# A change to a kernel

A Trainium2 kernel in Tile. Each change is traced through the code before it is run; then its result is given, and at the end why.

## The inputs

From the reference program:

~~~python
D_MODEL = 1024
BATCH = 1
SEQ = 256
DEPTH = 2
MLA_HEADS = 8
MLA_Q_LORA = 256
MLA_KV_LORA = 128
MLA_NOPE = 64
MLA_ROPE = 32
MLA_V = 64
MLA_WIDTH = MLA_HEADS * MLA_V
DIFF_HEADS = 4
DIFF_HEAD_DIM = 64
DIFF_WIDTH = DIFF_HEADS * 2 * DIFF_HEAD_DIM
DIFF_ROT = DIFF_HEAD_DIM // 4
ROPE_THETA = 500000.0
Q_BLOCK = 128
DEEPNORM_ALPHA = (2 * DEPTH) ** 0.25
DEEPNORM_BETA = (8 * DEPTH) ** -0.25
LN_EPS = 1e-5
RMS_EPS = 1e-6
IN_SPLITS = (MLA_Q_LORA, MLA_KV_LORA, MLA_ROPE, MLA_WIDTH,
             DIFF_WIDTH, DIFF_WIDTH, DIFF_WIDTH, DIFF_WIDTH, 2 * D_MODEL)
IN_COLS = sum(IN_SPLITS)
GRID_W = 64
CTX_LEN = 256
N_MIXERS = 2
N_HEADS = 16
N_KV_HEADS = 4
HEAD_DIM = 64
GROUP = N_HEADS // N_KV_HEADS
Q_WIDTH = N_HEADS * HEAD_DIM
KV_WIDTH = N_KV_HEADS * HEAD_DIM
WINDOW = 128
BLOCK = 128
SPAN = BLOCK + 2 * WINDOW
ROPE_BASE = 10000.0
AXIS_DIM = HEAD_DIM // 2
FOURIER_GROUPS = 4
FOURIER_GROUP_CH = D_MODEL // FOURIER_GROUPS
D_FF = 2816
N_MOD = 9
NEG_INF = -1e30
def setup_inputs(seed=0):
    out = dict(first_inputs(seed))
    for name, value in second_inputs(seed + 1).items():
        if name != "x":
            out[name + "_2"] = value
    return out
def setup_inputs(seed=0):
    import zlib
    import numpy as np
    out = dict(_drawn_inputs(seed))
    spreads = {}
    factors = {'g_q': 8.0,
     'w_q_up': 3.138,
     'g_kv': 8.0,
     'w_kv_up': 2.707,
     'diff_lambda': 3.002,
     'g_diff': 8.0,
     'w_branch_a': 2.687,
     'b_merge': 8.0,
     'mod_b_2': 4.091,
     'attn_bqkv_2': 8.0,
     'attn_sink_2': 8.0}
    for name, (base, spread) in spreads.items():
        noise = np.random.default_rng([zlib.crc32(name.encode()), seed]).standard_normal(out[name].shape)
        drawn = base * np.exp(spread * noise) if base else spread * noise
        out[name] = __import__('jax').numpy.asarray(drawn.astype(out[name].dtype))
    for name, factor in factors.items():
        out[name] = (out[name] * factor).astype(out[name].dtype)
    return out
~~~

## The kernel

This version passes the check below. Parts that the changes do not touch are left out, as marked.

~~~python
import math
from contextlib import ExitStack
import numpy as np
import concourse.bass as bass
import concourse.tile as tile
from concourse import mybir
from concourse._compat import with_exitstack
from concourse.masks import make_identity
F32 = mybir.dt.float32
F32R = mybir.dt.float32r
BF16 = mybir.dt.bfloat16
AF = mybir.ActivationFunctionType
ALU = mybir.AluOpType
AX = mybir.AxisListType
D, S, DEPTH = 1024, 256, 2
KD = D // 128
D_FF = 2816
KF = D_FF // 128
ALPHA = (2.0 * DEPTH) ** 0.25
MLA_SCALE = 1.0 / math.sqrt(96)
LAM_INIT = [0.8 - 0.6 * math.exp(-0.3 * l) for l in range(DEPTH)]
PAIRS = [((2 * g) * 4 + i, (2 * g + 1) * 4 + i) for g in range(2) for i in range(4)]
COL = {}
def _col(name, n):
    COL[name] = (sum(w for _, w in COL.values()), n)
for _l in range(DEPTH):
    _col(f"g_q{_l}", 2)
    _col(f"g_kv{_l}", 1)
    _col(f"g_diff{_l}", 1)
    _col(f"b_merge{_l}", 16)
# ... lines 31 to 39 left out
NC = sum(w for _, w in COL.values())
NHL = 4
NRAW = 5
class Net:
    def __init__(self, ctx, tc, d, stop=None):
        self.ctx, self.tc, self.nc, self.d, self.stop = ctx, tc, tc.nc, d, stop
        pool = lambda name, **k: ctx.enter_context(tc.tile_pool(name=name, **k))
        self.const = pool("const", bufs=1)
        self.wp = pool("wp", bufs=1)
        self.big = pool("big", bufs=1)
        self.tmp = pool("tmp", bufs=1)
        self.ps = pool("ps", bufs=1, space=bass.MemoryType.PSUM)
# ... lines 52 to 57 left out
    def A(self, shape, dtype, name):
        return self.big.tile(shape, dtype, tag="A", bufs=15, name=name)
    def t1(self, shape=(128, 256), dtype=F32, name="t1"):
        return self.tmp.tile(list(shape), dtype, tag="t1", bufs=6, name=name)
    def t2(self, shape=(128, 512), dtype=F32, name="t2"):
        return self.tmp.tile(list(shape), dtype, tag="t2", bufs=4, name=name)
    def small(self, n, name="sm"):
        return self.tmp.tile([128, n], F32, tag="sm", bufs=12, name=name, padded_shape=[128, 8])
    def mm(self, shape, name="mmps"):
        return self.ps.tile(shape, F32, tag="mm", bufs=4, name=name)
    def tr(self, shape, name="trps"):
        return self.ps.tile(shape, F32, tag="tr", bufs=2, name=name)
    def o(self, shape, name="ops"):
        return self.ps.tile(shape, F32, tag="o", bufs=2, name=name)
    def col(self, name, j=0, n=1):
        o, w = COL[name]
        return self.cols[:, o + j:o + j + n]
    def piece(self, src, parts=1, ahead=False):
        nc, n = self.nc, src.shape[-1]
        raw = self.wp.tile([128, 1024], F32, tag="raw", bufs=NRAW, name="raw")
# ... lines 78 to 80 left out
        else:
            hi = self.wp.tile([128, 1024], F32R, tag="hi", bufs=NHL, name="hi")
            lo = self.wp.tile([128, 1024], F32R, tag="lo", bufs=NHL, name="lo")
        for i in range(parts):
            c = slice(i * n // parts, (i + 1) * n // parts)
            nc.sync.dma_start(out=raw[:, c], in_=src[:, c])
            nc.scalar.activation(hi[:, c], raw[:, c], AF.Copy)
            nc.vector.tensor_tensor(lo[:, c], raw[:, c], hi[:, c], op=ALU.subtract)
        self.bg()
        return hi, lo
    def after(self, i):
        return self.tc.issue_after(i.ins)
    def mm3(self, out, w, x, start, stop):
        (wh, wl), (xh, xl) = w, x
        mm = self.nc.tensor.matmul
        mm(out, wh, xh, start=start, stop=False)
        mm(out, wh, xl, start=False, stop=False)
        self.last_mm = mm(out, wl, xh, start=False, stop=stop)
    def split(self, hi, lo, src, lo_eng=None):
        self.nc.scalar.activation(hi, src, AF.Copy)
        (lo_eng or self.nc.vector).tensor_tensor(lo, src, hi, op=ALU.subtract)
    def bg(self):
        self.bg_acc += self.bg_rate
        while self.bg_acc >= 1.0:
            self.bg_acc -= 1.0
            self.bg_step()
    def bg_step(self):
        while self.bgq:
            try:
                next(self.bgq[0])
                return
            except StopIteration:
                self.bgq.pop(0)
    def bg_until(self, key):
        while key not in self.mods_done:
            self.bg_step()
    def mod_task(self, l, r, half, vecs):
        nc = self.nc
        accs = [self.tmp.tile([128, 512], F32, tag="acc", bufs=2, name="acc") for _ in vecs]
        for kc in range(4):
            raw = self.wp.tile([128, 1024], F32, tag="raw", bufs=NRAW, name="mraw")
            nc.sync.dma_start(out=raw, in_=self.d["mod_w"][l, r, half, kc])
            for k2 in range(2):
                k = 2 * kc + k2
                w = raw[:, k2 * 512:(k2 + 1) * 512]
                for v, acc in zip(vecs, accs):
                    s = self.silu_c[:, v * KD + k:v * KD + k + 1]
                    if k == 0:
                        nc.vector.tensor_scalar(acc, w, s, None, op0=ALU.mult)
                    else:
                        nc.vector.scalar_tensor_tensor(acc, w, s, acc, op0=ALU.mult, op1=ALU.add)
            if kc < 3:
                yield
        pend = []
        for v, acc in zip(vecs, accs):
            parts = []
            for i in range(3):
                p = self.tmp.tile([128, 512], BF16, tag="modp", bufs=3, name="modp")
                if i < 2:
                    nc.scalar.activation(p, acc, AF.Copy)
                if i == 0:
                    nc.vector.tensor_tensor(acc, acc, p, op=ALU.subtract)
                elif i == 2:
                    nc.vector.tensor_tensor(p, acc, parts[1], op=ALU.subtract)
                parts.append(p)
            yield
            ps = self.tr([128, 4], name="modps")
            for jb in range(4):
                for i, p in enumerate(parts):
                    nc.tensor.matmul(ps[:, jb:jb + 1], p[:, jb * 128:(jb + 1) * 128], self.ones_bf,
                                     start=(i == 0), stop=(i == 2))
            c0 = r * KD + half * 4
            nc.vector.tensor_tensor(self.mod[l, v][:, c0:c0 + 4], ps, self.col(f"modb{l}", c0, 4), op=ALU.add)
        if half == 1:
            self.mods_done.add((l, r))
        yield
    def modcol(self, l, v, r, j=0, n=KD):
        return self.mod[l, v][:, r * KD + j:r * KD + j + n]
    def ln_new(self, zc, early=None):
        st = dict(zc=zc, early=early)
        for nm in ("C", "S1", "S2"):
            st[nm] = self.tmp.tile([128, 256], F32, tag="lnp", bufs=6, name="ln" + nm)
        return st
    def ln_block(self, st, j, ps, ax, gate):
        nc, zc = self.nc, st["zc"]
        if j == 1:
            with self.after(self.last_mm):
                cs = self.col_sums([[st["z0"]]], 1.0 / 128)
                cb = self.tr([128, 256], name="c_bc")
                self.bcast(cb, cs)
            nc.scalar.activation(st["C"], cb, AF.Copy)
            nc.vector.tensor_tensor(zc[:, 0], st["z0"], st["C"], op=ALU.subtract)
            nc.scalar.activation(st["S2"], zc[:, 0], AF.Square)
            nc.gpsimd.tensor_copy(st["S1"], zc[:, 0])
            if st.get("early"):
                self.early_block(st["early"], 0, zc[:, 0])
        comb = (lambda out, a: nc.vector.scalar_tensor_tensor(out, ps, gate, a, op0=ALU.mult, op1=ALU.add)) \
            if gate is not None else (lambda out, a: nc.vector.tensor_tensor(out, ps, a, op=ALU.add))
        z = zc[:, j]
        if j == 0:
            z0 = self.t1(name="z0")
            comb(z0, ax)
            st["z0"] = z0
            return
        else:
            axc = self.t1(name="axc")
            nc.gpsimd.tensor_tensor(axc, ax, st["C"], op=ALU.subtract)
            comb(z, axc)
        if st.get("early"):
            self.early_block(st["early"], j, z)
        if j == KD - 1:
            sq = self.t1(name="sq")
            nc.scalar.activation(sq, z, AF.Square)
            st["sq"] = sq
        else:
            sq = self.t1(name="sq")
            nc.scalar.activation(sq, z, AF.Square)
            nc.gpsimd.tensor_tensor(st["S1"], st["S1"], z, op=ALU.add)
            nc.gpsimd.tensor_tensor(st["S2"], st["S2"], sq, op=ALU.add)
    def col_sums(self, rows, scale):
        nc, n = self.nc, len(rows)
        sp = self.tr([n, 256], name="sum_ps")
        flat = [(i, t, j == 0 and i == 0, j == len(r) - 1 and i == n - 1) for i, r in enumerate(rows) for j, t in enumerate(r)]
        for i, t, first, last in flat:
            nc.tensor.matmul(sp, self.sel[:, 2 * i:2 * i + 2][:, :n] if n == 2 else self.sel[:, 0:1], t,
                             start=first, stop=last)
        sb = self.t1((128, 256), name="sum_sb")
        nc.scalar.activation(sb[0:n], sp, AF.Copy, scale=scale)
        tp = self.tr([128, 2, n], name="sum_tp")
        for t in range(2):
            nc.tensor.transpose(tp[:, t], sb[0:n, t * 128:(t + 1) * 128], self.ident[0:n, 0:n])
        sm = self.small(2 * n)
        nc.vector.tensor_copy(sm.rearrange("p (s t) -> p t s", s=n), tp)
        return sm
    def bcast(self, ps, cols):
        for t in range(2):
            self.nc.tensor.transpose(ps[:, t * 128:(t + 1) * 128],
                                     cols[:, t:t + 1].to_broadcast([128, 128]), self.ident)
    def rstd(self, out, mean_sq, eps, n):
        nc = self.nc
        v = self.small(n, "v")
        nc.vector.tensor_scalar(v, mean_sq, 1.0, eps, op0=ALU.mult, op1=ALU.add)
        nc.gpsimd.tensor_tensor(out, v, self.neg_half[:, :n], op=ALU.pow)
    def ln_stats(self, st):
        nc, zc = self.nc, st["zc"]
        sm = self.col_sums([[st["S1"], zc[:, KD - 1]], [st["S2"], st["sq"]]], 1.0 / D)
        db = self.tr([128, 256], name="d_bc")
        self.bcast(db, sm[:, 0:2])
        nd, r = [self.tmp.tile([128, 256], F32, tag="lnp", bufs=6, name=nm) for nm in ("lnD", "lnR")]
        nc.scalar.activation(nd, db, AF.Copy, scale=-1.0)
        m2 = self.small(2)
        nc.vector.tensor_tensor(m2, sm[:, 0:2], sm[:, 0:2], op=ALU.mult)
        var = self.small(2)
        nc.vector.tensor_tensor(var, sm[:, 2:4], m2, op=ALU.subtract)
        rs = self.small(2)
        self.rstd(rs, var, 1e-5, 2)
        rb = self.tr([128, 256], name="r_bc")
        self.bcast(rb, rs)
        nc.scalar.activation(r, rb, AF.Copy)
        st["nd"], st["r"] = nd, r
    def ln_apply(self, st, js, outs):
        nc, zc = self.nc, st["zc"]
        for j in js:
            nc.vector.tensor_tensor(zc[:, j], zc[:, j], st["nd"], op=ALU.add)
            nc.vector.tensor_tensor(zc[:, j], zc[:, j], st["r"], op=ALU.mult)
            outs(j, zc[:, j])
    def ln_finish(self, st, outs):
        self.ln_stats(st)
        self.ln_apply(st, range(KD), outs)
    def affine_hl(self, hi, lo, n, a, b):
        nc = self.nc
        nc.scalar.activation(hi, n, AF.Identity, scale=a, bias=b)
        h = self.t1(name="h32")
        nc.scalar.activation(h, n, AF.Identity, scale=a, bias=b)
        nc.vector.tensor_tensor(lo, h, hi, op=ALU.subtract)
    def early_new(self, ab):
        nc = self.nc
        ts = [self.A([128, 2, 3, 258], F32R, "early") for _ in range(3)]
        abk = ab.rearrange("p (i k) -> p k i", i=2)
        for q, t in enumerate(ts):
            n = 3 if q < 2 else 2
            src = abk[:, 3 * q:3 * q + n]
            nc.scalar.activation(t[:, 0, :n, 256:258], src, AF.Copy)
            nc.vector.tensor_tensor(t[:, 1, :n, 256:258], src, t[:, 0, :n, 256:258], op=ALU.subtract)
        return dict(ab=ab, g=lambda i, k: ts[k // 3][:, i, k % 3])
    def early_block(self, ea, j, z):
        nc, a = self.nc, ea["ab"][:, j:j + 1]
        hi, lo = ea["g"](0, j)[:, :256], ea["g"](1, j)[:, :256]
        h = self.t1(name="g32")
        nc.scalar.activation(hi, z, AF.Copy, scale=a)
        nc.vector.tensor_scalar(h, z, a, None, op0=ALU.mult)
        nc.vector.tensor_tensor(lo, h, hi, op=ALU.subtract)
    def early_fix(self, st, ps):
        nc, m = self.nc, ps.shape[0]
        w = self.small(2, "aw")[0:m]
        nc.vector.tensor_copy(w, ps[:, 256:258])
        t = self.t1(name="fix")[0:m]
        nc.vector.scalar_tensor_tensor(t, st["nd"][0:m], w[:, 0:1], ps[:, :256], op0=ALU.mult, op1=ALU.add)
        nc.vector.tensor_tensor(t, t, st["r"][0:m], op=ALU.mult)
        return t, w[:, 1:2]
    def mod_affine(self, g, b, l, v, rshift, name):
        nc = self.nc
        ab = self.const.tile([128, 2 * KD], F32, name="ab_" + name)
        nc.vector.scalar_tensor_tensor(ab[:, :KD], self.modcol(l, v, rshift + 1), 1.0, g, op0=ALU.add, op1=ALU.mult)
        nc.vector.scalar_tensor_tensor(ab[:, KD:], self.modcol(l, v, rshift + 1), 1.0, b, op0=ALU.add, op1=ALU.mult)
        nc.vector.tensor_tensor(ab[:, KD:], ab[:, KD:], self.modcol(l, v, rshift), op=ALU.add)
        return ab
    def scaled(self, g, n, s, name):
        t = self.const.tile([128, n], F32, name=name)
        self.nc.vector.tensor_scalar(t, g, s, None, op0=ALU.mult)
        return t
    def setup(self):
        nc, d, const = self.nc, self.d, self.const
        self.cols = const.tile([128, NC], F32, name="cols")
        nc.sync.dma_start(out=self.cols, in_=d["cols"])
        self.tab1 = const.tile([128, 3, 256], F32, tag="tab", name="tab1")
        nc.sync.dma_start(out=self.tab1, in_=d["tab1"])
        self.ident = const.tile([128, 128], F32, name="ident")
        make_identity(nc, self.ident)
        self.ident_bf = const.tile([128, 128], BF16, name="ident_bf")
        nc.vector.tensor_copy(self.ident_bf, self.ident)
        for nm, val, n, dt in (("neg_half", -0.5, 8, F32), ("ones_bf", 1.0, 1, BF16)):
            t = const.tile([128, n], dt, name=nm)
            nc.vector.memset(t, val)
            setattr(self, nm, t)
        self.sel = const.tile([128, 4], F32, name="sel")
        nc.vector.memset(self.sel, 0.0)
        nc.vector.memset(self.sel[:, 0:4:3], 1.0)
        self.nlam = [self.lam(l) for l in range(DEPTH)]
        self.silu_c = const.tile([128, 2 * KD], F32, name="silu_c")
        with self.after(self.lam_exp):
            nc.scalar.activation(self.silu_c, self.col("c", 0, 2 * KD), AF.Silu)
        self.mod = {}
        for l, v in ((0, 0), (0, 1), (1, 0)):
            self.mod[l, v] = const.tile([128, (5 if v else 9) * KD], F32, name=f"mod{l}{v}")
        self.mods_done = set()
        for l in range(2):
            for r in range(9):
                for half in range(2):
                    self.bgq.append(self.mod_task(l, r, half, [0, 1] if l == 0 and r < 5 else [0]))
    def proj_block(self, w, xhl, out):
        wh, wl = w
        m = out.shape[0]
        for k in range(KD):
            self.mm3(out, (wh[:, k * m:(k + 1) * m], wl[:, k * m:(k + 1) * m]), xhl(k), k == 0, k == KD - 1)
    def lam(self, l):
        nc = self.nc
        lp = self.t2((128, 4, 64), name="lp")
        nc.sync.dma_start(out=lp, in_=self.d["lam"][l].partition_broadcast(128))
        pr = self.t1((128, 2, 64), name="lpr")
        nc.vector.tensor_tensor(pr, lp[:, 0:4:2, :], lp[:, 1:4:2, :], op=ALU.mult)
        s = self.small(2, "lams")
        nc.vector.reduce_sum(s, pr, axis=AX.X)
        e = self.small(2, "lame")
        self.lam_exp = nc.scalar.activation(e, s, AF.Exp)
        nl = self.const.tile([128, 1], F32, name=f"neglam{l}")
        nc.vector.scalar_tensor_tensor(nl, e[:, 1:2], -LAM_INIT[l], e[:, 0:1], op0=ALU.add, op1=ALU.subtract)
        return nl
    def rms(self, src_list, sq_list, gcols, scale, eps, name):
        nc = self.nc
        sp = self.col_sums([sq_list], scale)
        r = self.small(2)
        self.rstd(r, sp, eps, 2)
        yield
        rb = self.tr([128, 256], name="rms_bc")
        self.bcast(rb, r)
        outs = []
        for i, src in enumerate(src_list):
            h = self.t1(name="rmsn")
            nc.vector.scalar_tensor_tensor(h, src, gcols[:, i:i + 1], rb, op0=ALU.mult, op1=ALU.mult)
            outs.append(h)
        yield outs
    def block1(self, l, src, ln_next):
# ... lines 354 to 356 left out
        W = d["w_in"][l]
        tab = self.tab1
        cos_m, sin_m = tab[:, 2], tab[:, 2]
        nlam = self.nlam[l]
        gdiff = self.scaled(self.col(f"g_diff{l}"), 1, 1.0 - LAM_INIT[l], f"gdiff{l}")
        self.bg_rate = 0.0
        st = src.get("st")
        raw = []
        if st is None:
            for i in range(4):
                w = src["first"].pop(0) if src["first"] else self.piece(W[i] if i < 3 else d["w_kr"][l])
                ps = self.mm([128, 256])
                self.proj_block(w, xhl, ps[0:64] if i == 3 else ps)
                raw.append((ps, None))
        else:
            self.ln_stats(st)
            ex = lambda k: [st["early"]["g"](i, k) for i in range(2)]
            pss = []
            for i in range(4):
                ps = self.mm([128, 258])
                ps = ps[0:64] if i == 3 else ps
                self.proj_block(st["ahead"][i], ex, ps)
                pss.append(ps)
                if i == 1:
                    self.ln_apply(st, range(0, 3), src["outs"])
                    raw.append(self.early_fix(st, pss[0]))
            self.ln_apply(st, range(3, KD), src["outs"])
            raw += [self.early_fix(st, ps) for ps in pss[1:]]
        def biased(out, i, func=AF.Identity):
            ps, b = raw[i]
            if b is None:
                nc.scalar.activation(out, ps, AF.Copy if func == AF.Identity else func)
            else:
                nc.scalar.activation(out, ps, func, bias=b)
        cq, cqsq = [], []
        for i in range(2):
            t, q = self.t1(name="cq"), self.t1(name="cqsq")
            biased(t, i)
            biased(q, i, AF.Square)
            cq.append(t), cqsq.append(q)
        rms_q = self.rms(cq, cqsq, self.col(f"g_q{l}", 0, 2), 1.0 / 256, 1e-6, "cq")
        next(rms_q)
        cqhl = self.t2((128, 2, 256), F32R, name="cqh"), self.t2((128, 2, 256), F32R, name="cql")
        ckv, ckvsq = self.t1(name="ckv"), self.t1(name="ckvsq")
        biased(ckv, 2)
        biased(ckvsq, 2, AF.Square)
        rms_kv = self.rms([ckv], [ckvsq], self.col(f"g_kv{l}"), 1.0 / 128, 1e-6, "ckv")
        next(rms_kv)
        kvhl = self.t2((128, 2, 256), F32R, name="kvhl")
        kvh, kvl = kvhl[:, 0], kvhl[:, 1]
        def low_rank():
            for i, t in enumerate(next(rms_q)):
                self.split(cqhl[0][:, i], cqhl[1][:, i], t)
            self.split(kvh, kvl, next(rms_kv)[0])
        if st is None:
            krr = raw[3][0]
        else:
            krr = self.t1(name="krr")
            biased(krr[0:64], 3)
        kr, kr2 = self.t1(name="kr"), self.t1(name="kr2")
        nc.vector.tensor_tensor(kr[0:32], krr[0:32], cos_m[0:32], op=ALU.mult)
        nc.vector.tensor_tensor(kr2[0:32], krr[32:64], sin_m[32:64], op=ALU.mult)
        nc.vector.tensor_tensor(kr[0:32], kr[0:32], kr2[0:32], op=ALU.add)
        krh = self.t1(dtype=F32R, name="krh")
        nc.scalar.activation(krh[0:32], kr[0:32], AF.Copy)
        nc.vector.tensor_tensor(kr[0:32], kr[0:32], krh[0:32], op=ALU.subtract)
        ka = [self.A([128, 8, 256], F32R, nm) for nm in ("kah", "kal")]
        self.bg_rate = self.rates["gate"]
        sg = self.A([128, 2, 4, 256], F32, "sg")
        qa = [self.A([128, 8, 256], F32R, nm) for nm in ("qah", "qal")]
        va = [self.A([128, 2, 4, 3, 64], F32R, nm) for nm in ("vah", "val")]
        for v in va:
            nc.gpsimd.memset(v[:, :, :, 1, :].bitcast(F32), 0.0)
        wq, wkv = [], []
        def branch_gate(g, j):
            ps = self.mm([128, 256])
            self.proj_block(self.piece(W[3 + 4 * g + j]), xhl, ps)
            nc.scalar.activation(sg[:, g, j], ps, AF.Silu)
        def q_up(hp, h2):
            if h2 == 0:
                wq.append(self.piece(d["w_q_up"][l, hp]))
            wh, wl = wq[hp]
            ps = self.mm([128, 2, 256])
            for i in range(2):
                hh = h2 * 2 + i
                for k in range(2):
                    cs = slice((k * 4 + hh) * 128, (k * 4 + hh + 1) * 128)
                    self.mm3(ps[:, i], (wh[:, cs], wl[:, cs]), (cqhl[0][:, k], cqhl[1][:, k]), k == 0, k == 1)
            q32, r2 = self.t2((128, 2, 256), name="q32"), self.t2((128, 2, 256), name="q32b")
            nc.scalar.activation(q32[0:64], ps[0:64], AF.Copy)
            both = lambda t: t.rearrange("p (o c) -> p o c", o=1).to_broadcast([32, 2, 256])
            nc.vector.tensor_tensor(q32[64:96], ps[64:96], both(cos_m[64:96]), op=ALU.mult)
            nc.vector.tensor_tensor(r2[64:96], ps[96:128], both(sin_m[96:128]), op=ALU.mult)
            nc.vector.tensor_tensor(q32[64:96], q32[64:96], r2[64:96], op=ALU.add)
            hs = slice(hp * 4 + h2 * 2, hp * 4 + h2 * 2 + 2)
            self.split(qa[0][0:96, hs], qa[1][0:96, hs], q32[0:96])
        def k_up(h2):
            if not wkv:
                wkv.append(self.piece(d["w_kv_up"][l]))
            wh, wl = wkv[0]
            ps = self.mm([128, 2, 256])
            for i in range(2):
                cs = slice((h2 * 2 + i) * 64, (h2 * 2 + i + 1) * 64)
                self.mm3(ps[0:64, i], (wh[:, cs], wl[:, cs]), (kvh, kvl), True, True)
            hs = slice(h2 * 2, h2 * 2 + 2)
            for i, k in enumerate((krh.bitcast(F32), kr)):
                nc.scalar.activation(ka[i][64:96, hs], k[0:32].rearrange("p (o c) -> p o c", o=1).to_broadcast([32, 2, 256]), AF.Copy)
            self.split(ka[0][0:64, hs], ka[1][0:64, hs], ps[0:64])
        def v_up(t):
            wh, wl = wkv[0]
            ps = self.mm([128, 4, 2, 64])
            ts = slice(t * 128, (t + 1) * 128)
            self.mm3(ps, (kvh[:, ts], kvl[:, ts]), (wh[:, 512:], wl[:, 512:]), True, True)
            self.split(va[0][:, t, :, 0:3:2], va[1][:, t, :, 0:3:2], ps)
        for g, j, extra in ((0, 0, []), (0, 1, []), (0, 2, [(q_up, 0, 0)]), (0, 3, [(q_up, 0, 1)]), (1, 0, [(q_up, 1, 0)]),
# ... lines 472 to 476 left out
            for f, *a in extra:
                f(*a)
            if st is not None:
                src["late"](4 * g + j, st["zc"][:, 4 * g + j])
        self.bg_rate = self.rates["rope"]
        shuf = [(i ^ 8) if i < 16 else i for i in range(32)]
        qk = []
        for g in range(2):
            t = self.A([128, 2, 4, 256], F32R, "qkd")
            for j in range(4):
                ps = self.mm([128, 256])
                self.proj_block(self.piece(W[11 + 4 * g + j]), xhl, ps)
                self.rope(t[:, 0, j], t[:, 1, j], ps, tab[:, 0], tab[:, 1], shuf)
            qk.append(t)
        qd, kd = qk
        vd = self.A([128, 2, 2, 512], F32R, "vd")
        for c in range(2):
            pss = [self.mm([128, 256]) for _ in range(2)]
            for kh in range(2):
                wh, wl = self.piece(W[19 + 2 * c + kh])
                for t in range(2):
                    for k4 in range(4):
                        k = kh * 4 + k4
                        ts = slice(t * 128, (t + 1) * 128)
                        cs = slice(k4 * 256, (k4 + 1) * 256)
                        self.mm3(pss[t], (xh[:, k, ts], xl[:, k, ts]), (wh[:, cs], wl[:, cs]), k == 0, k == KD - 1)
            for t in range(2):
                cs = slice(c * 256, (c + 1) * 256)
                self.split(vd[:, 0, t, cs], vd[:, 1, t, cs], pss[t])
        self.bg_rate = self.rates["attn"]
        gt = [self.A([128, 8, 256], F32, f"gate{g}") for g in range(2)]
        gates = list(range(16))
        def gate():
            if gates:
                j = gates.pop(0)
                ps = self.mm([128, 256])
                self.proj_block(self.piece(W[23 + j]), xhl, ps)
                nc.scalar.activation(gt[j // 8][:, j % 8], ps, AF.Identity, bias=self.col(f"b_merge{l}", j))
        yb = self.A([128, 2, 4, 256], F32R, "yb")
        ya_box = []
        def diff_scores(h):
            scs = [self.mm([128, 2, 256], name="sc") for c in range(2)]
            rw = [slice(0, 64), slice(64, 128)]
            for qb in range(2):
                qs = slice(qb * 128, (qb + 1) * 128)
                for i, (a, b) in enumerate(((0, 0), (0, 1), (1, 0))):
                    for c in range(2):
                        nc.tensor.matmul(scs[c][:, qb], qd[rw[c], a, h, qs], kd[rw[c], b, h], start=(i == 0), stop=(i == 2))
            ps, den, rec = [], self.small(4, "den"), self.small(4, "rec")
            for c in range(2):
                nm = self.small(2, "nm")
                nc.vector.reduce_max(nm, scs[c], axis=AX.X, negate=True)
                nc.vector.tensor_scalar(nm, nm, 0.125, None, op0=ALU.mult)
                p = self.t2((128, 2, 256), name="p")
                for qb in range(2):
                    nc.scalar.activation(p[:, qb], scs[c][:, qb], AF.Exp, scale=0.125, bias=nm[:, qb:qb + 1],
                                         accum_out=den[:, 2 * c + qb:2 * c + qb + 1])
                ps.append(p)
            nc.vector.reciprocal(rec, den)
            nc.vector.tensor_scalar(rec[:, 2:4], rec[:, 2:4], nlam, None, op0=ALU.mult)
            for qb in range(2):
                nc.scalar.activation(ps[0][:, qb], ps[0][:, qb], AF.Copy, scale=rec[:, qb:qb + 1])
                nc.vector.scalar_tensor_tensor(ps[0][:, qb], ps[1][:, qb], rec[:, 2 + qb:3 + qb], ps[0][:, qb], op0=ALU.mult, op1=ALU.add)
            return ps[0]
        def transposed(p):
            tp = self.tr([128, 2, 256], name="tp")
            for qb in range(2):
                for kb in range(2):
                    nc.tensor.transpose(tp[:, kb, qb * 128:(qb + 1) * 128], p[:, qb, kb * 128:(kb + 1) * 128], self.ident)
            pth, ptl = self.t2((128, 2, 256), F32R, name="pth"), self.t2((128, 2, 256), F32R, name="ptl")
            self.split(pth, ptl, tp)
            return pth, ptl
        def diff_av(h, pt):
            pth, ptl = pt
            ov = self.o([128, 256])
            for kb in range(2):
                vs = slice(h * 128, (h + 1) * 128)
                self.mm3(ov, (vd[:, 0, kb, vs], vd[:, 1, kb, vs]), (pth[:, kb], ptl[:, kb]), kb == 0, kb == 1)
            sq, os = self.t1(name="osq"), self.t1(name="osg")
            nc.scalar.activation(sq, ov, AF.Square)
            nc.vector.tensor_tensor(os, ov, sg[:, 1, h], op=ALU.mult)
            return os, sq
        def diff_out(h, oo):
            rms = self.rms([oo[0]], [oo[1]], gdiff, 1.0 / 128, 1e-5, "yb")
            def rest():
                self.split(yb[:, 0, h], yb[:, 1, h], next(rms)[0])
            return (lambda: next(rms)), rest
        mla = {}
        def mla_scores(hd):
            if hd % 2 == 0:
                mla["den"] = self.small(4, "den")
            den, e = mla["den"], hd % 2
            sc = self.mm([128, 2, 256], name="sc")
            for qb in range(2):
                qs = slice(qb * 128, (qb + 1) * 128)
                self.mm3(sc[:, qb], (qa[0][0:96, hd, qs], qa[1][0:96, hd, qs]), (ka[0][0:96, hd], ka[1][0:96, hd]), True, True)
            nm = self.small(2, "nm")
            nc.vector.reduce_max(nm, sc, axis=AX.X, negate=True)
            nc.vector.tensor_scalar(nm, nm, MLA_SCALE, None, op0=ALU.mult)
            p = self.t2((128, 2, 256), name="p")
            for qb in range(2):
                mla["exp"] = nc.scalar.activation(p[:, qb], sc[:, qb], AF.Exp, scale=MLA_SCALE, bias=nm[:, qb:qb + 1],
                                                  accum_out=den[:, 2 * e + qb:2 * e + qb + 1])
            if e == 1:
                mla["rec"] = self.small(4, "rec")
                nc.vector.reciprocal(mla["rec"], den)
            return p
        def mla_av(hd, pt):
            pr, e = hd // 2, hd % 2
            if e == 0:
                mla["ov"] = self.o([128, 256])
            ov = mla["ov"]
            for kb in range(2):
                vv = [v[:, kb, pr, e:e + 2] for v in va]
                self.mm3(ov, vv, (pt[0][:, kb], pt[1][:, kb]), e == 0 and kb == 0, e == 1 and kb == 1)
            return ov
        def mla_out(hd, ov):
            if hd % 2 == 0:
                return None, None
            pr = hd // 2
            if not ya_box:
                ya_box.append(self.A([128, 2, 4, 256], F32R, "ya"))
            ya = ya_box[0]
            w = self.pair_wide(mla["rec"])
            os = self.t1(name="osg")
            nc.vector.tensor_tensor(os, ov, sg[:, 0, pr], op=ALU.mult)
            def rest():
                nc.vector.tensor_tensor(os, os, self.pair_bcast(w), op=ALU.mult)
                self.split(ya[:, 0, pr], ya[:, 1, pr], os)
# ... lines 606 to 609 left out
        rest = None
        for i, (sc_, av_, out_, h) in enumerate(steps):
            pt = transposed(ps_.pop(i))
            if i + 1 < len(steps):
                ps_[i + 1] = steps[i + 1][0](steps[i + 1][3])
            gate()
# ... lines 616 to 632 left out
        if l == 0:
            for q in range(4):
                nc.scalar.activation(ax[:, 2 * q:2 * q + 2], ax[:, 2 * q:2 * q + 2], AF.Copy, scale=ALPHA)
        with self.after(mla["exp"]):
            for q in range(4):
# ... lines 638 to 642 left out
        for j in range(8):
            wh, wl = self.piece(d["w_branch"][l, j])
            ps = self.mm([128, 2, 256])
            for g, y in enumerate((ya, yb)):
                for k in range(4):
                    cs = slice((g * 4 + k) * 128, (g * 4 + k + 1) * 128)
                    self.mm3(ps[:, g], (wh[:, cs], wl[:, cs]), (y[:, 0, k], y[:, 1, k]), k == 0, k == 3)
            u, v = self.t1(name="mu"), self.t1(name="mv")
            nc.vector.tensor_tensor(u, ps[:, 0], gt[0][:, j], op=ALU.mult)
            nc.vector.tensor_tensor(v, ps[:, 1], gt[1][:, j], op=ALU.mult)
            nc.gpsimd.tensor_tensor(u, u, v, op=ALU.add)
            self.split(mh[:, j], ml[:, j], u)
            if src.get("side"):
# ... lines 656 to 658 left out
    def out_proj(self, wsrc, hl, ax, gate, early, ahead=()):
        st = self.ln_new(self.A([128, 8, 256], F32, "zc"), self.early_new(early) if early is not None else None)
        st["ahead"], ahead = [], list(ahead)
        for j in range(8):
            ps = self.mm([128, 256])
            if j >= 4 and ahead:
                st["ahead"].append(self.piece(ahead.pop(0), ahead=True))
            self.proj_block(self.piece(wsrc(j)), lambda k: (hl[0][:, k], hl[1][:, k]), ps)
            self.ln_block(st, j, ps, ax[:, j], gate and gate(j))
        return st
    @staticmethod
    def flat(ap):
        return ap.rearrange("p a b -> p (a b)")
    def pair_wide(self, rec):
        w = self.t1((128, 2, 2, 64), name="rbw")
        self.nc.gpsimd.tensor_copy(w, rec.rearrange("p (e q o) -> p q e o", e=2, o=1).to_broadcast([128, 2, 2, 64]))
        return w
    def pair_bcast(self, w):
        rb = self.tr([128, 256], name="rb")
        for qb in range(2):
            self.nc.tensor.transpose(rb[:, qb * 128:(qb + 1) * 128], w[:, qb].rearrange("p e c -> p (e c)"), self.ident)
        return rb
    def rope(self, hi, lo, ps, cos, sin, shuf, bias=None, scale=1.0):
        nc = self.nc
        a, b = self.t1(name="ra"), self.t1(name="rb")
        if bias is None:
            nc.scalar.activation(a, ps, AF.Copy)
        else:
            nc.scalar.activation(a, ps, AF.Identity, bias=bias, scale=scale)
        self.rope_sb(a, b, cos, sin, shuf)
        self.split(hi, lo, a)
    def rope_sb(self, a, b, cos, sin, shuf):
        nc = self.nc
        nc.vector.stream_shuffle(b, a, shuf)
        nc.gpsimd.tensor_tensor(a, a, cos, op=ALU.mult)
        nc.vector.tensor_tensor(b, b, sin, op=ALU.mult)
        nc.vector.tensor_tensor(a, a, b, op=ALU.add)
    def h_tiles(self, n, name):
        if n == 512:
            t = [[self.A([128, 4, 512], F32R, f"{name}{i}{q}") for q in range(2)] for i in range(2)]
            return lambda i, j, s=slice(0, 512): t[i][j // 4][:, j % 4, s]
        t = [self.A([128, 8, 256], F32R, f"{name}{i}") for i in range(2)]
        return lambda i, j, s=slice(0, 256): t[i][:, j, s]
    def next_input(self, src):
        nc, pr = self.nc, src["prep"]
        h = src["hx"] if "hx" in src else self.h_tiles(256, "h")
        ab, s = pr["ab"], src.get("s", slice(0, 256))
        ax = self.A([128, 8, 256], F32, "ax") if pr["ga"] is not None else None
        def outs(j, n):
            self.affine_hl(h(0, j, s), h(1, j, s), n, ab[:, j:j + 1], ab[:, KD + j:KD + j + 1])
        def late():
            for j in range(KD):
                nc.scalar.activation(ax[:, j], src["st"]["zc"][:, j], AF.Identity, scale=pr["ga"][:, j:j + 1], bias=pr["ba"][:, j:j + 1])
        return h, ax, outs, late
    def prep(self, l, jln, ln, rshift, name, v=0, ax=True):
        g, b = self.col(f"g{l}{jln}", 0, KD), self.col(f"b{l}{jln}", 0, KD)
        self.bg_until((ln, rshift + 1))
        return dict(ab=self.mod_affine(g, b, ln, v, rshift, name),
                    ga=self.scaled(g, KD, ALPHA, "ga" + name) if ax else None,
                    ba=self.scaled(b, KD, ALPHA, "ba" + name) if ax else None)
    def ffn(self, l, f, src, nxt, ahead):
        nc, d = self.nc, self.d
        st = src["st"]
        h, ax, outs, late = self.next_input(src)
        tiles = []
# ... lines 724 to 738 left out
        st = self.ln_new(self.A([128, 8, 256], F32, "zc"), self.early_new(pr["ab"]) if ahead else None)
# ... lines 740 to 749 left out
        return dict(st=st, prep=pr)
    def ff_ahead(self, l, f):
        return [self.d["ffn_wi"][l, f, m, :, i * 1024:(i + 1) * 1024] for m in range(2) for i in (1, 0)]
    def ff_early(self, l, f, st, m):
        g = st["early"]["g"]
        ex = lambda k: (g(0, k), g(1, k))
        pss = [(self.o if m == 2 else self.mm)([128, 258], name="early_ps") for _ in range(2)]
        for i in (1, 0):
            w = st["ahead"].pop(0) if st["ahead"] else self.piece(self.d["ffn_wi"][l, f, m, :, i * 1024:(i + 1) * 1024])
            self.proj_block(w, ex, pss[i])
        return pss
    def ff_early_out(self, st, m, pss, tiles):
        nc = self.nc
        if m % 4 == 0:
            tiles.append(self.A([128, 4, 2, 256], F32R, "hf"))
        t = tiles[-1]
        ug, bg_ = self.early_fix(st, pss[1])
        ua, ba = self.early_fix(st, pss[0])
        nc.scalar.activation(ug, ug, AF.Silu, bias=bg_)
        nc.vector.scalar_tensor_tensor(ua, ua, ba, ug, op0=ALU.add, op1=ALU.mult)
        self.split(t[:, m % 4, 0], t[:, m % 4, 1], ua)
    def ff_up(self, l, f, h, n, early, m, tiles):
        nc, d = self.nc, self.d
        per = 2048 // (2 * n)
# ... lines 774 to 835 left out
    def gate_cols(self, l, v, r):
        c = self.modcol(l, v, 3 * r + 2)
        if r != 1:
            c = self.scaled(c, KD, 0.5, f"gate{l}{v}{r}")
        return lambda j: c[:, j:j + 1]
    def attention(self, ins_x, src_c, nxt):
# ... lines 842 to 845 left out
        W = d["wqkv"]
        bv = self.t1(name="bv")
        nc.sync.dma_start(out=bv, in_=d["bv"].partition_broadcast(128))
        sink = self.const.tile([128, 16], F32, name="sink")
# ... lines 850 to 856 left out
        def q_block(b):
            ps = self.mm([128, 256])
            self.proj_block(self.piece(W[b]), lambda k: (h(0, k, xs), h(1, k, xs)), ps)
            self.rope(q[0][:, b], q[1][:, b], ps, cos, sin, shuf, bias=bq8[:, b:b + 1], scale=0.125)
# ... lines 861 to 890 left out
        def scores(b, qb):
# ... lines 892 to 895 left out
            P = pair[b]
# ... lines 897 to 920 left out
        def probs(b, qb, ps):
            qs = slice(qb * 128, (qb + 1) * 128)
            for e in range(2):
                pt = pair[b]["pt"][e]
                tp = self.tr([128, 4, 128], name="tp")
                for kb in range(4):
                    nc.tensor.transpose(tp[:, kb], ps[e][:, kb * 128:(kb + 1) * 128], self.ident)
                self.split(pt[:, 0, :, qs], pt[:, 1, :, qs], tp)
# ... lines 929 to 955 left out
        st = self.out_proj(lambda j: d["attn_wo"][j], oT, ax, self.gate_cols(0, 0, 1), pr["ab"], self.ff_ahead(0, 1))
        return dict(st=st, prep=pr)
# ... lines 958 to 989 left out
        st = self.out_proj(lambda j: d["fourier_wo"][j], f, ax, self.gate_cols(1, 0, 1), pr["ab"], self.ff_ahead(1, 1))
        return dict(st=st, prep=pr)
    def run(self):
# ... lines 993 to 995 left out
        first = [self.piece(d["w_in"][0, 0], 2)]
# ... lines 997 to 1004 left out
        st = self.block1(0, dict(h=xh, l=xl, first=first, x=d["x"]), self.col("lng0", 0, 2 * KD))
        xh, xl = self.A([128, 8, 256], F32R, "xh"), self.A([128, 8, 256], F32R, "xl")
        spill = [self.dram.tile([128, 8, 256], F32, name=f"x_spill{i}") for i in range(2)]
        def spilled(i):
            g, b = self.col(f"lng{i}", 0, KD), self.col(f"lnb{i}", 0, KD)
            ga, ba = self.scaled(g, KD, ALPHA, f"gas{i}"), self.scaled(b, KD, ALPHA, f"bas{i}")
            def put(j, n):
                a = self.t1(name="axsp")
                nc.scalar.activation(a, n, AF.Identity, scale=ga[:, j:j + 1], bias=ba[:, j:j + 1])
                nc.sync.dma_start(out=spill[i][:, j], in_=a)
            return put
        put0, put1 = spilled(0), spilled(1)
        def outs0(j, n):
            self.affine_hl(xh[:, j], xl[:, j], n, self.col("lng0", j), self.col("lnb0", j))
        h00 = []
        def ctx_in(j):
            if j == 0:
                self.bg_until((0, 1))
                h00.append(self.h_tiles(512, "h00"))
                h00.append(self.A([128, 8, 256], F32, "ctx32"))
                nc.sync.dma_start(out=h00[1], in_=d["ctx"])
                one = self.const.tile([128, 2 * KD], F32, name="onez")
                nc.vector.memset(one[:, :KD], 1.0)
                nc.vector.memset(one[:, KD:], 0.0)
                h00.append(self.mod_affine(one[:, :KD], one[:, KD:], 0, 1, 0, "c00"))
            h, ab = h00[0], h00[2]
            self.affine_hl(h(0, j, slice(0, 256)), h(1, j, slice(0, 256)), h00[1][:, j], ab[:, j:j + 1], ab[:, KD + j:KD + j + 1])
        st = self.block1(1, dict(h=xh, l=xl, st=st, outs=outs0, late=put0, side=ctx_in, x=spill[0]), None)
# ... lines 1033 to 1035 left out
        def outs1(j, n):
            s = slice(256, 512)
            self.affine_hl(h00(0, j, s), h00(1, j, s), n, abx[:, j:j + 1], abx[:, KD + j:KD + j + 1])
            put1(j, n)
        self.ln_finish(st, outs1)
        self.tab2 = self.const.tile([128, 2, 256], F32, tag="tab", name="tab2")
        nc.sync.dma_start(out=self.tab2, in_=d["tab2"])
        self.mask = self.const.tile([128, 2, 128], BF16, name="mask")
# ... lines 1044 to 1059 left out
        res = self.A([128, 8, 256], F32, "res")
        def last(j, n):
            nc.scalar.activation(res[:, j], n, AF.Identity, scale=self.col("g12", j), bias=self.col("b12", j))
            if j % 2:
                nc.sync.dma_start(out=d["out"][:, j - 1:j + 1], in_=res[:, j - 1:j + 1])
        self.ln_finish(src["st"], last)
def _blocks(w, n=128):
    K, C = w.shape
    return np.ascontiguousarray(w.reshape(K // 128, 128, C // n, n).transpose(2, 1, 0, 3)).reshape(C // n, 128, -1)
def _colsof(v):
    return v.reshape(-1, 128).T
def _tables():
    f = np.float32
    pos = np.arange(S, dtype=f)
    def ang(theta, half, p):
        inv = (f(theta) ** (-np.arange(half, dtype=f) / f(half))).astype(f)
        return (p[:, None] * inv[None, :]).astype(f)
# ... lines 1077 to 1108 left out
    return dict(tab1=tab1, tab2=tab2, mask=mask, dft=dft)
def layout(x, w_in, g_q, w_q_up, g_kv, w_kv_up, diff_lambda, g_diff, w_branch_a, w_branch_b, b_merge,
           w_out, ln_gamma, ln_beta, c_2, ctx_2, c_ctx_2, mod_w_2, mod_b_2, ln_g_2, ln_b_2, ffn_wi_2,
           ffn_wo_2, attn_wqkv_2, attn_bqkv_2, attn_wo_2, attn_sink_2, fourier_wo_2):
# ... lines 1113 to 1115 left out
    def half_cols(w, cols):
        b = [np.ascontiguousarray(w[kh * 512:(kh + 1) * 512, cols:cols + 256].reshape(4, 128, 256).transpose(1, 0, 2)).reshape(128, 1024)
             for kh in range(2)]
        return b
# ... lines 1120 to 1171 left out
def build(ctx: ExitStack, tc: tile.TileContext, d, stop=None):
    Net(ctx, tc, d, stop).run()
def kernel(**inputs):
# ... lines 1175 to 1178 left out
    d = {k: nc.dram_tensor("in_" + k, v.shape, mybir.dt.from_np(v.dtype), kind="ExternalInput").ap()
         for k, v in arrays.items()}
    d["out"] = nc.dram_tensor("out_x", (128, KD, S), F32, kind="ExternalOutput").ap()
# ... lines 1182 to 1187 left out
~~~

## The check

Each version is built for the chip and then run in the instruction-level simulator with its race detector on. The run must end, and the outputs must be finite and agree with the reference within bounds. A version can fail by a data race, a semaphore race, a deadlock, NaN or inf, wrong values, a read of memory that it has not written, or a refusal by the build. The simulator fills memory that was never written with NaN and refuses most reads of bytes that still belong to an earlier tile. Tile gives a tile its slot at its first write; tiles of one tag take their slots in the order in which the code first writes them, while other ready work may be reordered; a deadlock over slots is found when the kernel is built.

## Change 1, to the kernel above

~~~diff
--- before.py
+++ after.py
@@ -165,9 +165,8 @@
         nc, zc = self.nc, st["zc"]
         if j == 1:
             with self.after(self.last_mm):
-                cs = self.col_sums([[st["z0"]]], 1.0 / 128)
                 cb = self.tr([128, 256], name="c_bc")
-                self.bcast(cb, cs)
+                nc.tensor.matmul(cb, self.mean128, st["z0"], start=True, stop=True)
             nc.scalar.activation(st["C"], cb, AF.Copy)
             nc.vector.tensor_tensor(zc[:, 0], st["z0"], st["C"], op=ALU.subtract)
             nc.scalar.activation(st["S2"], zc[:, 0], AF.Square)
@@ -198,20 +197,13 @@
             nc.gpsimd.tensor_tensor(st["S1"], st["S1"], z, op=ALU.add)
             nc.gpsimd.tensor_tensor(st["S2"], st["S2"], sq, op=ALU.add)
     def col_sums(self, rows, scale):
-        nc, n = self.nc, len(rows)
-        sp = self.tr([n, 256], name="sum_ps")
-        flat = [(i, t, j == 0 and i == 0, j == len(r) - 1 and i == n - 1) for i, r in enumerate(rows) for j, t in enumerate(r)]
-        for i, t, first, last in flat:
-            nc.tensor.matmul(sp, self.sel[:, 2 * i:2 * i + 2][:, :n] if n == 2 else self.sel[:, 0:1], t,
-                             start=first, stop=last)
-        sb = self.t1((128, 256), name="sum_sb")
-        nc.scalar.activation(sb[0:n], sp, AF.Copy, scale=scale)
-        tp = self.tr([128, 2, n], name="sum_tp")
-        for t in range(2):
-            nc.tensor.transpose(tp[:, t], sb[0:n, t * 128:(t + 1) * 128], self.ident[0:n, 0:n])
-        sm = self.small(2 * n)
-        nc.vector.tensor_copy(sm.rearrange("p (s t) -> p t s", s=n), tp)
-        return sm
+        ps = self.tr([128, 2 * len(rows)], name="sum_ps")
+        for i, tiles in enumerate(rows):
+            for t in range(2):
+                for j, z in enumerate(tiles):
+                    self.nc.tensor.matmul(ps[:, 2 * i + t:2 * i + t + 1], z[:, t * 128:(t + 1) * 128], self.ones[scale],
+                                          start=j == 0, stop=j == len(tiles) - 1)
+        return ps
     def bcast(self, ps, cols):
         for t in range(2):
             self.nc.tensor.transpose(ps[:, t * 128:(t + 1) * 128],
@@ -223,17 +215,17 @@
         nc.gpsimd.tensor_tensor(out, v, self.neg_half[:, :n], op=ALU.pow)
     def ln_stats(self, st):
         nc, zc = self.nc, st["zc"]
-        sm = self.col_sums([[st["S1"], zc[:, KD - 1]], [st["S2"], st["sq"]]], 1.0 / D)
+        sp = self.col_sums([[st["S1"], zc[:, KD - 1]], [st["S2"], st["sq"]]], D)
+        sm = self.small(4)
+        nc.vector.tensor_copy(sm, sp)
         db = self.tr([128, 256], name="d_bc")
         self.bcast(db, sm[:, 0:2])
         nd, r = [self.tmp.tile([128, 256], F32, tag="lnp", bufs=6, name=nm) for nm in ("lnD", "lnR")]
         nc.scalar.activation(nd, db, AF.Copy, scale=-1.0)
-        m2 = self.small(2)
-        nc.vector.tensor_tensor(m2, sm[:, 0:2], sm[:, 0:2], op=ALU.mult)
-        var = self.small(2)
-        nc.vector.tensor_tensor(var, sm[:, 2:4], m2, op=ALU.subtract)
-        rs = self.small(2)
-        self.rstd(rs, var, 1e-5, 2)
+        m2, v, rs = self.small(2), self.small(2), self.small(2)
+        nc.vector.scalar_tensor_tensor(m2, sm[:, 0:2], -1.0, sm[:, 0:2], op0=ALU.mult, op1=ALU.mult)
+        nc.vector.scalar_tensor_tensor(v, m2, 1e-5, sm[:, 2:4], op0=ALU.add, op1=ALU.add)
+        nc.gpsimd.tensor_tensor(rs, v, self.neg_half[:, :2], op=ALU.pow)
         rb = self.tr([128, 256], name="r_bc")
         self.bcast(rb, rs)
         nc.scalar.activation(r, rb, AF.Copy)
@@ -303,9 +295,12 @@
             t = const.tile([128, n], dt, name=nm)
             nc.vector.memset(t, val)
             setattr(self, nm, t)
-        self.sel = const.tile([128, 4], F32, name="sel")
-        nc.vector.memset(self.sel, 0.0)
-        nc.vector.memset(self.sel[:, 0:4:3], 1.0)
+        self.ones = {}
+        for n in (D, 256, 128):
+            self.ones[n] = const.tile([128, 1], F32, name=f"ones{n}")
+            nc.vector.memset(self.ones[n], 1.0 / n)
+        self.mean128 = const.tile([128, 128], F32, name="mean128")
+        nc.vector.memset(self.mean128, 1.0 / 128)
         self.nlam = [self.lam(l) for l in range(DEPTH)]
         self.silu_c = const.tile([128, 2 * KD], F32, name="silu_c")
         with self.after(self.lam_exp):
@@ -381,7 +376,7 @@
                     self.ln_apply(st, range(0, 3), src["outs"])
                     raw.append(self.early_fix(st, pss[0]))
             self.ln_apply(st, range(3, KD), src["outs"])
-            raw += [self.early_fix(st, ps) for ps in pss[1:]]
+            raw.append(self.early_fix(st, pss[1]))
         def biased(out, i, func=AF.Identity):
             ps, b = raw[i]
             if b is None:
@@ -394,13 +389,15 @@
             biased(t, i)
             biased(q, i, AF.Square)
             cq.append(t), cqsq.append(q)
-        rms_q = self.rms(cq, cqsq, self.col(f"g_q{l}", 0, 2), 1.0 / 256, 1e-6, "cq")
+        rms_q = self.rms(cq, cqsq, self.col(f"g_q{l}", 0, 2), 256, 1e-6, "cq")
         next(rms_q)
         cqhl = self.t2((128, 2, 256), F32R, name="cqh"), self.t2((128, 2, 256), F32R, name="cql")
+        if st is not None:
+            raw.append(self.early_fix(st, pss[2]))
         ckv, ckvsq = self.t1(name="ckv"), self.t1(name="ckvsq")
         biased(ckv, 2)
         biased(ckvsq, 2, AF.Square)
-        rms_kv = self.rms([ckv], [ckvsq], self.col(f"g_kv{l}"), 1.0 / 128, 1e-6, "ckv")
+        rms_kv = self.rms([ckv], [ckvsq], self.col(f"g_kv{l}"), 128, 1e-6, "ckv")
         next(rms_kv)
         kvhl = self.t2((128, 2, 256), F32R, name="kvhl")
         kvh, kvl = kvhl[:, 0], kvhl[:, 1]
@@ -411,6 +408,7 @@
         if st is None:
             krr = raw[3][0]
         else:
+            raw.append(self.early_fix(st, pss[3]))
             krr = self.t1(name="krr")
             biased(krr[0:64], 3)
         kr, kr2 = self.t1(name="kr"), self.t1(name="kr2")
@@ -557,7 +555,7 @@
             nc.vector.tensor_tensor(os, ov, sg[:, 1, h], op=ALU.mult)
             return os, sq
         def diff_out(h, oo):
-            rms = self.rms([oo[0]], [oo[1]], gdiff, 1.0 / 128, 1e-5, "yb")
+            rms = self.rms([oo[0]], [oo[1]], gdiff, 128, 1e-5, "yb")
             def rest():
                 self.split(yb[:, 0, h], yb[:, 1, h], next(rms)[0])
             return (lambda: next(rms)), rest
~~~

### Trace

1. The hunks, in the diff's order.
 - `ln_block`: column sums plus broadcast become one matmul of `self.mean128` with `st["z0"]` into `cb` (tag `tr`, 2 banks).
 - `col_sums`: the `sel` matmuls, the `sum_sb` copy (tag `t1`), the transposes and the SBUF result (tag `sm`) go. It now returns a PSUM tile `[128, 2*len(rows)]` of tag `tr`.
 - `ln_stats`: key `D`, a copy to `sm`, the variance in two fused vector ops, and `pow` directly.
 - `setup`: `sel` goes; `ones1024`, `ones256`, `ones128` `[128,1]` and `mean128` `[128,128]` come.
 - `block1`: the `early_fix` of `pss[2]` and of `pss[3]` move later, and two `rms` calls take 256 and 128.
 - `diff_out`: `rms` takes 128.

2. Does the `ln_block` matmul give the former value? With `lhsT = mean128`, `cb[m, n] = sum_k (1/128) * z0[k, n]`. This is the mean of block 0 over its 128 features for token n, on every partition m. The old path computed the same sum per token, scaled it by 1/128 and transposed a broadcast of it. Operands are F32 in SBUF, and the output is 256 fp32 = 1024 B in one bank. `z0` is written by `comb(z0, ax)` at j = 0 and `cb` is read by `nc.scalar.activation(st["C"], cb, AF.Copy)`, which Tile orders behind the matmul. `self.last_mm` at j = 1 is the projection's last matmul, already issued. Equal.

3. The loops of the new `col_sums`, for `ln_stats` with rows `[S1, zc7]`, `[S2, sq]`. Trip i=0, t=0: column 0 gets `S1[:, 0:128].T @ ones` with start, then `zc7[:, 0:128].T @ ones` with stop. Trip i=0, t=1: column 1. Last trip i=1, t=1: column 3 gets S2 and `sq` of tokens 128 to 255. Each output is `[128,1]`, with tokens on partitions. Column order is sum t0, sum t1, square t0, square t1, so `sm[:, 0:2]` and `sm[:, 2:4]` keep their meaning.

4. Can a start at column 1 harm column 0 in the same bank? The Trainium skill's PSUM page says `first_mm` clears the written bits of the whole 2 KiB bank over the touched quadrants, not the data, and that an interrupted open group would lose its partial sum. Here j is the innermost loop, so column 0 has received both addends before column 1 starts. Nothing later accumulates into column 0. Matmuls start and complete in program order, so the clear falls between groups. No sum is lost.

5. Who now reads a PSUM result? In `rms`, `self.rstd(r, sp, eps, 2)` runs `nc.vector.tensor_scalar(v, mean_sq, ...)`, and VectorE may read PSUM. The GpSimd `pow` reads `v` and `neg_half`, both SBUF. In `ln_stats`, `tensor_copy(sm, sp)` evacuates first; `bcast` and the fused ops read `sm`. GpSimd meets no PSUM operand, and each vector op has at most one PSUM input.

6. The variance. `m2 = (sm * -1) * sm = -mean²`. Then `v = (m2 + 1e-5) + E[z²]`, which is var + eps, and `rs = v^-0.5`. Former: `var = E - m2`, then `*1 + eps`. The same up to rounding. The fused ops' scalars are immediates. `m2`, `v`, `rs` are first written in the order of their calls.

7. Scales and keys. `self.ones` holds 1024, 256 and 128 with values 1/n, all exact in fp32. The printed callers pass `D`, 256, 128 and 128. A caller in left-out code still passing 1.0/n, or using `self.sel`, would fail; none is printed. The memsets stand in `setup`. The names are distinct, and `neg_half` and `ones_bf`, made in one loop through variable `t` with `bufs=1` and both kept live, show that `name` separates the tags. `self.ones_bf` is another attribute.

8. Is `raw` long enough at each use when `st` is set? `raw[0]` is appended in the loop at i = 1, and `raw[1]` after `ln_apply`. `biased` for 0 and 1 follows. `raw[2]` is appended before `biased(ckv, 2)`, and `raw[3]` before `biased(krr[0:64], 3)`. With `st is None`, all four come from the first loop and no new append runs. Indices agree.

9. Could tag `t1` (6 slots) deadlock at the second layer? One point is less forgiving: with t outside j, `cqsq0` is read again at t = 1, after `cqsq1`, so it cannot be freed before `cqsq1` is written. Count: fix0, fix1, cq0, cqsq0, cq1, cqsq1 is six even if fix0 had not been freed, and fix0 ends with the second `biased` of i = 0. Next fix2: fix0 and fix1 are done. Then ckv, ckvsq: live are cq0, cq1, fix2, ckv, ckvsq, which is five. Then fix3 makes six at most; fix2 and ckvsq end before krr. Then cq0, cq1, ckv, krr, kr, kr2 is six with fix3 done, and krh takes the place of krr or kr2. In `low_rank`, cq0, cq1, ckv, kr, krh plus the first `rmsn` is six, and cq0 is done before the second `rmsn`. No cycle: no wait depends on a later write.

10. The other tags. `mm` has 4 banks, `pss[0..3]` fill them, and `pss[2]`, `pss[3]` live longer; the next printed `mm` tile is in `branch_gate`, after both fixes, and `bg_rate` is 0. `tr` needs fewer tiles than before: one for sums instead of two. `sm` (12) loses users. `st["nd"]` and `st["r"]` stay live until fix3, and the next `lnp` tiles come in `out_proj`. No shortage.

11. Space in SBUF. Tag A is 15*8192 = 122880; `raw`, `hi`, `lo` are 13*4096 = 53248. The tmp tags: 6144 + 8192 + 384 + 4096 + 3072 + 6144 = 28032. Sum 204160. The limit by the Trainium skill's SBUF page is about 208 KiB, leaving about 8,700 for `const`. The printed const tiles include `tab` 3072, `ident` 512, `ident_bf` 256, `mask` 512 and the `mod` tiles 736. `cols` at roughly 340 columns is about 1360, and the many 32 and 64 B tiles about 1500. This comes near 8000, part of it from left-out lines. The growth is 512 + 3*32 - 32 = 576 B. The estimate stays below that, by a thin margin. The exact sum cannot be formed, so a small risk of refusal remains.

12. Matmul legality. The new moving operand is F32 `[128,1]` and the stationary `z[:, t*128:(t+1)*128]` is F32 `[128,128]`; both carry the same dtype. `S1`, `S2`, `zc`, `sq`, `cqsq`, `ckvsq` and `osq` are all F32 with full 128 partitions. `mod_task` already uses one-column outputs in a shared bank with the same start pattern, in bf16.

13. Weighing. Arithmetic, layout, accumulation groups and slot order all hold. The riskiest new access is the vector read of `sp` in PSUM after several start flags in one bank, closed by `start=j == 0, stop=j == len(tiles) - 1` with j innermost. The remaining doubts are the thin SBUF margin and unseen callers of `sel` or `col_sums`. The forecast is that the version passes.

Verdict before the run: it passes the check (chance of passing: 84 in 100).

### Result

The version passed the check.

## Why change 1 passed

A near version deadlocked:

~~~text
DeadlockException: Deadlock detected!
Tile tab2_6256 (needed by I-6257, InstDMACopy from kernel.py::1037) is waiting for a slot of tag 'tab' of pool 'const' (bufs=1); all of that tag's slots are held by tab1_104.
Tile cqsq_3305 (needed by I-3307, InstActivation from kernel.py::385) is waiting for a slot of tag 't1' of pool 'tmp' (bufs=6); all of that tag's slots are held by cq_3300, cq_3304, cqsq_3301, fix_3287, fix_3292, fix_3297.
Tile hi_3640 (needed by I-3643, InstActivation from kernel.py::87) is waiting for a slot of tag 'hi' (without tag= or offset=, a tile's tag is its name) of pool 'wp' (bufs=4); all of that tag's slots are held by hi_3479, hi_3516, hi_3572, hi_3603.
[cut]
~~~

From that version to this one:

~~~diff
--- before.py
+++ after.py
@@ -377,5 +377,5 @@
                     raw.append(self.early_fix(st, pss[0]))
             self.ln_apply(st, range(3, KD), src["outs"])
-            raw += [self.early_fix(st, ps) for ps in pss[1:]]
+            raw.append(self.early_fix(st, pss[1]))
         def biased(out, i, func=AF.Identity):
             ps, b = raw[i]
@@ -393,4 +393,6 @@
         next(rms_q)
         cqhl = self.t2((128, 2, 256), F32R, name="cqh"), self.t2((128, 2, 256), F32R, name="cql")
+        if st is not None:
+            raw.append(self.early_fix(st, pss[2]))
         ckv, ckvsq = self.t1(name="ckv"), self.t1(name="ckvsq")
         biased(ckv, 2)
@@ -407,4 +409,5 @@
             krr = raw[3][0]
         else:
+            raw.append(self.early_fix(st, pss[3]))
             krr = self.t1(name="krr")
             biased(krr[0:64], 3)
~~~

The change could most easily have broken in tag `t1`, which has 6 slots. The old `col_sums` read each tile whole in one matmul, so `cqsq` 0 was free before `cqsq` 1 was needed. The new one has `for t in range(2):` outside `for j, z in enumerate(tiles):`. The t = 1 read of `cqsq` 0 therefore comes after the t = 0 read of `cqsq` 1 on TensorE, whose matmuls complete in program order.

The near version wrote all remaining fixes first, with `for ps in pss[1:]`. Its message shows `cqsq_3305` waiting while `cq_3300`, `cq_3304`, `cqsq_3301`, `fix_3287`, `fix_3292` and `fix_3297` hold the slots. By write order, the three fixes are likely those of `pss[1]`, `pss[2]` and `pss[3]`. The first ends only when `cqsq` 1 is written. The other two end only in later `biased` calls, and both `cq` tiles wait for the RMS result. None can free a slot.

Here `raw.append(self.early_fix(st, pss[2]))` stands after `next(rms_q)`, and the one for `pss[3]` after `next(rms_kv)`. When `cqsq` 1 is written, only fix 1, the two `cq` tiles and `cqsq` 0 must be live, so it is the fifth. The deciding rule, first write takes a slot in code order, is the check's. The blocked tag is the message's.

On a chip. No chip run of this version is shown, and a pass in the simulator leaves that open.

The trace in hindsight. Step 9 decided it: it saw that `cqsq0` cannot be freed before `cqsq1` is written, and counted the slots of `t1` with the moved fixes. Recounted, its sums agree with the printed lines. Step 9's tail rests partly on unseen lines, because the call of `low_rank` is not printed. Step 7 left open other callers of `col_sums` or `self.sel`. Step 11 guessed the width of `cols` and the small const tiles. The passing run settles all three for the checker: slots sufficed, no caller broke and the space fitted.

To carry over. When a reduction's loops are reordered so that its first input is read again after its last, count the pool slots with all inputs live together, plus every tile of the same tag already written whose last reader comes later in the code.
